# A change to a kernel

A Trainium2 kernel in raw Bass. Each change is traced through the code before it is run; then its result is given, and at the end why.

## The inputs

From the reference program:

~~~python
D_MODEL = 1024
BATCH = 1
SEQ = 512
DEPTH = 2
HEAD_DIM = 64
ROT_DIM = HEAD_DIM // 4
ROPE_THETA = 500000.0
BLOCK = 128
NORM_EPS = 1e-6
RWKV_HEADS = 6
RWKV_WIDTH = RWKV_HEADS * HEAD_DIM
DECAY_RANK = 64
ICL_RANK = 64
GN_EPS = 64e-5
DECAY_SCALE = math.exp(-0.5)
DSA_HEADS = 4
DSA_WIDTH = DSA_HEADS * HEAD_DIM
IDX_HEADS = 8
IDX_DIM = 32
IDX_ROT_DIM = IDX_DIM // 4
DSA_TOPK = 256
DIL_WINDOWS = (128, 512, 2048)
DIL_RATES = (1, 4, 16)
DIL_GROUPS = 3
DIL_HEADS_PER_GROUP = 2
DIL_HEADS = DIL_GROUPS * DIL_HEADS_PER_GROUP
DIL_WIDTH = DIL_HEADS * HEAD_DIM
MIX_WIDTH = RWKV_WIDTH + DSA_WIDTH + DIL_WIDTH
PLE_DIM = 256
RWKV_COLS = (RWKV_WIDTH, RWKV_WIDTH, RWKV_WIDTH, RWKV_WIDTH, DECAY_RANK, ICL_RANK)
RWKV_IN_WIDTH = 4 * RWKV_WIDTH + DECAY_RANK + ICL_RANK
DSA_COLS = (DSA_WIDTH, HEAD_DIM, HEAD_DIM, IDX_HEADS * IDX_DIM, IDX_DIM, IDX_HEADS, DSA_WIDTH)
DSA_IN_WIDTH = 2 * DSA_WIDTH + 2 * HEAD_DIM + IDX_HEADS * IDX_DIM + IDX_DIM + IDX_HEADS
def setup_inputs(seed=0):
    out = dict(first_inputs(seed))
    for name, value in second_inputs(seed + 1).items():
        if name != "x":
            out[name + "_2"] = value
    return out
def setup_inputs(seed=0):
    import zlib
    import numpy as np
    out = dict(_drawn_inputs(seed))
    spreads = {}
    factors = {'rwkv_k_k': 3.395,
     'rwkv_ln_g': 4.351,
     'rwkv_ln_b': 4.35,
     'ple_norm_g': 3.194,
     'norm1_w_2': 3.547,
     'q_norm_w_2': 8.0,
     'k_norm_w_2': 8.0,
     'dn_norm_w_2': 11.891,
     'norm2_w_2': 8.0}
    for name, (base, spread) in spreads.items():
        noise = np.random.default_rng([zlib.crc32(name.encode()), seed]).standard_normal(out[name].shape)
        drawn = base * np.exp(spread * noise) if base else spread * noise
        out[name] = __import__('jax').numpy.asarray(drawn.astype(out[name].dtype))
    for name, factor in factors.items():
        out[name] = (out[name] * factor).astype(out[name].dtype)
    return out
~~~

## The kernel

This version passes the check below. Parts that the changes do not touch are left out, as marked.

~~~python
import math
from contextlib import ExitStack, contextmanager
import numpy as np
import concourse.bass as bass
from concourse import mybir
F32 = mybir.dt.float32
U32 = mybir.dt.uint32
ALU = mybir.AluOpType
ACT = mybir.ActivationFunctionType
AX = mybir.AxisListType
P = 128
S = 512
D = 1024
KT = D // P
TT = S // P
DEPTH = 2
HD = 64
# ... lines 18 to 25 left out
NORM_EPS = 1e-6
# ... lines 27 to 32 left out
    parts = {}
# ... lines 34 to 118 left out
        self.ps, self.c, self.cols, self.last, self.table = ps, c, cols, last, None
# ... lines 120 to 135 left out
def phase(nc, ending=(), **counts):
# ... lines 137 to 156 left out
class Own:
    def __init__(self, eng, sem):
        self.eng, self.sem, self.n = eng, sem, 0
    def mark(self, ins):
        self.n += 1
        ins.then_inc(self.sem, 1)
        return self.n
    def step(self, ins):
        self.mark(ins)
        self.eng.wait_ge(self.sem, self.n)
    def settle(self):
        self.eng.wait_ge(self.sem, self.n)
# ... lines 169 to 174 left out
    with phase(nc, loaded=0) as (block, s):
        @block.sync
        def _(sp):
            for target, source in pairs:
                sp.dma_start(target, source).then_inc(s["loaded"], 16)
    return s["loaded"], 16 * len(pairs)
def norm(nc, M, src, gain, out, scratch=None, shift=None, source=None, params=None, meanwhile=None, bank=7):
# ... lines 182 to 184 left out
        rstd = buffer(nc, stack, "rstd", [P, P])
        with phase(nc, squared=0, summed=0, root_ready=0, inverse=0, spread=0, dve=0, shifted=0) as (block, s):
# ... lines 187 to 226 left out
def project(nc, M, weights, n, kt, src, unroll, finish, ready, ring=None):
    ps = M.ps
# ... lines 229 to 233 left out
        with phase(nc, landed=unroll, tile_done=unroll, bank_free=unroll) as (block, s):
            @block.sync
            def _(sp):
                for u in range(unroll):
                    sp.dma_start(ring[:, u], weights(u)).then_inc(s["landed"][u], 16)
                if rounds > 1:
                    with sp.Fori(1, rounds) as r:
                        for u in range(unroll):
                            sp.wait_ge(s["tile_done"][u], r)
                            sp.dma_start(ring[:, u], weights(r * unroll + u)).then_inc(s["landed"][u], 16)
# ... lines 244 to 254 left out
                        last.then_inc(s["tile_done"][u], 1)
            @block.scalar
            def _(act):
                for u in range(unroll):
                    act.sem_inc(s["bank_free"][u], 1)
                with act.Fori(0, rounds) as r:
                    for u in range(unroll):
                        act.wait_ge(s["tile_done"][u], r + 1)
                        finish(act, r * unroll + u, ps[:, u, :]).then_inc(s["bank_free"][u], 1)
# ... lines 264 to 273 left out
        self.multiplied = 0
# ... lines 275 to 298 left out
    def __init__(self, nc, M, tiles, kt, src, ring, slots, banks, landed=None, base=0):
        self.nc, self.ps, self.tiles, self.kt, self.src, self.banks = nc, M.ps, tiles, kt, src, banks
        self.ring, self.slots, self.landed, self.base = ring, slots, landed, base
        self.products = kt * len(tiles)
        self.multiplied = self.taken = self.requested = 0
    def attach(self, s):
        self.s = s
        self.landed = self.landed or s["side_landed"]
# ... lines 307 to 310 left out
    def request_early(self, sp, free=None):
# ... lines 312 to 316 left out
    def load(self, sp, first=0, last=None):
# ... lines 318 to 371 left out
        self.nc, self.M, self.z, self.jobs, self.kept, self.turned = nc, M, z, jobs, kept, turned
# ... lines 373 to 377 left out
        return sum(len(self.parts(i)) for i in range(j))
# ... lines 379 to 394 left out
        for j, (tile, _) in enumerate(self.jobs):
# ... lines 396 to 414 left out
        self.summed = upto
# ... lines 416 to 423 left out
def token_major(nc, M, weights, width, src, out, slices, ready, w=None, turn=None, early=None):
    ps = M.ps
# ... lines 426 to 428 left out
        with phase(nc, landed=0, tile_done=0, copied=0, **(Turning.SEMAPHORES if turn else {})) as (block, s):
# ... lines 430 to 432 left out
                def _(pool):
                    turn.scale(pool)
            @block.sync
            def _(sp):
                sp.dma_start(w[:, :, :], weights).then_inc(s["landed"], 16)
                if early:
                    early(sp)
                if turn:
                    turn.repeat_keys(sp)
# ... lines 442 to 450 left out
                    last.then_inc(s["tile_done"], 1)
# ... lines 452 to 454 left out
            def _(dve):
                for t in range(TT):
                    dve.wait_ge(s["tile_done"], t + 1)
                    nc.vector.tensor_copy(out[:, t, :], ps[:, 4 + t, 0:width]).then_inc(s["copied"], 1)
                    if turn:
                        turn.add(dve, (t + 1) * len(turn.jobs) // TT)
# ... lines 461 to 465 left out
def attention(nc, M, jobs, maxima, sums, side, beside=None, between=None, room=None, early=None):
    ps, n = M.ps, len(jobs)
# ... lines 468 to 473 left out
        minus_max, inverse = sb("minus_max", [P, 2, 2]), sb("inverse", [P, 2, 2])
        made_scores = lambda job: ps[:, 0:2, 0:job.keys]
        with phase(nc, side.landed, scores_ready=0, bank_free=0, max_ready=0, exp_done=0, probs_ready=0, transposed=0,
                   probs_t_ready=0, pv_done=0, out_done=0, dve=0, beside=0, between=0, **SideProjection.SEMAPHORES) as (block, s):
# ... lines 478 to 480 left out
            def _(sp):
                side.load(sp)
                if early:
                    early(sp)
            @block.gpsimd
            def _(pool):
                if beside:
                    beside(pool, s)
# ... lines 489 to 594 left out
def index_topk(nc, M, z, tok, bias, side, ada, c, raw_gate, following):
    ps = M.ps
    with ExitStack() as stack:
# ... lines 598 to 601 left out
        with phase(nc, scored=0, relu_done=0, added=0, c_ready=0, gate_ready=0, dve=0, **SideProjection.SEMAPHORES,
# ... lines 603 to 606 left out
            def _(sp):
                ada.load(sp, 0, ADA_SLOTS)
                side.load(sp, side.slots, side.slots + beside(0) // side.kt)
                for u in range(units):
                    if u + ADA_SLOTS < units:
                        ada.load(sp, u + ADA_SLOTS, u + ADA_SLOTS + 1)
                    side.load(sp, min(tiles, side.slots + beside(u) // side.kt), min(tiles, side.slots + beside(u + 1) // side.kt))
                following.request_early(sp, lambda sp, j: sp.wait_ge(s["side_done"], tiles + j - side.slots + 1))
            @block.tensor
            def _(pe):
                for g in range(6):
# ... lines 618 to 620 left out
                    for q in range(4):
                        rows = slice(32 * q, 32 * q + 32)
                        nc.tensor.matmul(ps[:, q, 0:(b + 1) * P], z[rows, A_IQ + pack, b * P:(b + 1) * P],
                                         z[rows, A_IK, 0:(b + 1) * P], start=True, stop=True,
                                         tile_position=(32 * q, 0)).then_inc(s["scored"], 1)
# ... lines 626 to 677 left out
def attention_branches(nc, M, h, y, w_attn, w_tok, w_rwkv, w_ada, ada_rows, raw, mixed_z, dg, maxima, sums, make_h):
    with ExitStack() as stack:
# ... lines 680 to 685 left out
        ring = sb("side_ring", [P, 4, KT, P])
# ... lines 687 to 690 left out
        early = 5
# ... lines 692 to 707 left out
                def _(dve):
                    nc.vector.memset(raw[:, :, 0:1], 0.0).then_inc(s["cleared"], 1)
# ... lines 710 to 720 left out
        for g in range(3):
            for t in range(TT):
                v0 = V_D0 if g == 0 else V_D1 + P * (g - 1)
                heads = lambda u: (tok[:, u, v0:v0 + HD], tok[:, u, v0 + HD:v0 + 2 * HD])
                if g == 0:
                    here, first = slice(t * P, (t + 1) * P), max(t - 1, 0)
# ... lines 727 to 762 left out
    ps = M.ps
# ... lines 764 to 779 left out
        with phase(nc, side.landed, moved=groups, eyes=0, lt_ready=0, t_ready=0, inv_ready=0, half_copied=0, made=0, product_used=0, dve=0,
                   **side.SEMAPHORES) as (block, s):
# ... lines 782 to 787 left out
            def _(sp):
                for g in range(groups):
                    for (_, here), (_, there) in zip(*here_there):
                        sp.dma_start(inv[there, g], lower[here, g]).then_inc(s["moved"][g], 16)
                side.load(sp)
                for g in range(groups):
                    sp.wait_ge(s["moved"][g], 32)
# ... lines 795 to 865 left out
def combine_and_prepare(nc, M, dg, od, maxima, sums, y, room, z, at, bt, kt_, bonus, end_decay, up, gates, side, raw, sbt, col):
    ps = M.ps
# ... lines 868 to 870 left out
    diag, first, top = room[:, 0:6, :], room[:, 6, :], room[:, 7, :]
# ... lines 872 to 874 left out
    with phase(nc, logs=0, diag_ready=0, group_spread=0, first_ready=0, centred=0, share_exp=0, combined=0,
               tanh_done=0, raised=0, sig_done=0, kk_made=0, squares=0, normed=0, root=0, inv_norm=0, kk_spread=0,
               kk_ready=0, log_ready=0, exps=0, scale_ready=0, rk_ready=0, rk_summed=0, stay_ready=0, gate_raw=0, gate_kept=0,
               gate_landed=2, gate_done=0, dve=0, **OWN_LANDED) as (block, s):
        gates.attach(dict(side_landed=s["gate_landed"], side_done=s["gate_done"], side_taken=s["gate_raw"]))
        side.attach(s)
        @block.sync
        def _(sp):
            gates.load(sp)
            side.load(sp)
# ... lines 885 to 904 left out
                nc.tensor.matmul(ps[32 * j:32 * j + 32, 3, :], M.c("head_rows"), tmp[:, j, :], start=True,
                                 stop=True).then_inc(s["normed"], 1)
# ... lines 907 to 910 left out
                nc.tensor.matmul(ps[:, kk_bank[j], :], M.c("head_spread")[w, :], norms[w, :], start=True,
                                 stop=True, tile_position=(32 * j, 0)).then_inc(s["kk_spread"], 1)
# ... lines 913 to 1021 left out
def rwkv_branch(nc, M, x, h, y, raw, z, dg, maxima, sums, up, w_gate, w_out, w_proj, p_layer, embedded, ple_gate, col):
    ps = M.ps
    with ExitStack() as outer:
# ... lines 1025 to 1035 left out
        add = lambda j: (w_out(j)[:, RP:KT, :], lambda dve, made: nc.vector.tensor_tensor(x[:, j, :], made, x[:, j, :], ALU.add))
        with ExitStack() as stack:
            sbt = lambda name, shape: buffer(nc, stack, name, shape)
            room = raw[:, :, :].rearrange("p j n -> p (j n)")[:, 0:KT * S].rearrange("p (j n) -> p j n", n=S)
            keep = lambda j: (w_gate(j), lambda act, made: nc.scalar.activation(raw[:, j, 1:S + 1], made, ACT.Copy))
            gates = SideProjection(nc, M, [keep(R_G + j) for j in range(RP)], KT, h, sbt("gate_ring", [P, 2, KT, P]), 2, (7,))
# ... lines 1042 to 1067 left out
                def _(sp):
                    side.request_early(sp)
                @block.scalar
                def _(act):
                    nc.scalar.activation(z[:, R_G:R_G + 3, :], z[:, R_G:R_G + 3, :], ACT.Silu).then_inc(s["gated"], 1)
# ... lines 1073 to 1102 left out
                def _(sp):
                    sp.dma_start(proj, w_proj[:, 0:BEFORE]).then_inc(s["embed_landed"], 16)
                    sp.dma_start(emb, p_layer).then_inc(s["embed_landed"], 16)
                    for j in range(KT):
                        sp.dma_start(held_out(j), w_out(j)[:, 0:RP, :]).then_inc(out_landed, 16)
                    sp.wait_ge(s["embed_landed"], 32)
# ... lines 1109 to 1141 left out
                def _(act):
                    for c in range(NCH):
                        act.wait_ge(s["y_made"], c + 1)
                        nc.scalar.activation(y[:, 0:RP, c * CH:(c + 1) * CH], part(3 + c % 2), ACT.Copy).then_inc(s["y_ready"], 1)
# ... lines 1146 to 1177 left out
def group_norm(nc, M, y, scale, offset, proj, emb, embedded):
    ps = M.ps
    sq, rstd = buffer(nc, None, "sq", [P, RP, S]), buffer(nc, None, "rstd", [P, S])
    with phase(nc, mean_made=0, centred=0, squared=0, var_made=0, eased=0, inv_ready=0, root=0, spread=0, weighed=0, scaled=0, y_done=0,
               embed_made=0, embed_kept=0) as (block, s):
        @block.tensor
        def _(pe):
# ... lines 1185 to 1193 left out
                nc.tensor.matmul(ps[32 * j:32 * j + 32, 3, :], M.c("head_rows"), sq[:, j, :], start=True, stop=True).then_inc(s["var_made"], 1)
# ... lines 1195 to 1197 left out
            for j in range(RP):
                w = slice(32 * j, 32 * j + 32)
                nc.tensor.matmul(ps[:, j, :], M.c("head_spread")[w, :], rstd[w, :], start=True, stop=True,
                                 tile_position=(32 * j, 0)).then_inc(s["spread"], 1)
# ... lines 1202 to 1243 left out
    ps = M.ps
    banks = (7, 3, 4, 5, 6, 0, 1, 2)
    with phase(nc, (landed,), tile_done=0, added=0) as (block, s):
# ... lines 1247 to 1258 left out
                        last.then_inc(s["tile_done"], 1)
        @block.vector
        def _(dve):
            for j, bank in enumerate(banks):
                dve.wait_ge(s["tile_done"], j + 1)
                nc.vector.tensor_tensor(x[:, j, :], ps[:, bank, :], x[:, j, :], ALU.add).then_inc(s["added"], 1)
    return s["added"], 0
def add_projection(nc, M, weights, n, kt, src, x, gain=None, ready=None, free=1, ring=None):
    ps = M.ps
    with ExitStack() as stack:
        if ring is None:
            ring = buffer(nc, stack, "weight_ring", [P, 4, kt, P])
        with phase(nc, landed=4, tile_done=0, added=0) as (block, s):
            @block.sync
            def _(sp):
                for j in range(n):
                    if j >= 4:
                        sp.wait_ge(s["tile_done"], j - 3)
                    sp.dma_start(ring[:, j % 4], weights(j)).then_inc(s["landed"][j % 4], 16)
# ... lines 1278 to 1288 left out
                    last.then_inc(s["tile_done"], 1)
            @block.vector
            def _(dve):
                for j in range(n):
                    dve.wait_ge(s["tile_done"], j + 1)
                    if gain is None:
                        ins = nc.vector.tensor_tensor(x[:, j, :], ps[:, j % 4, :], x[:, j, :], ALU.add)
                    else:
                        ins = nc.vector.scalar_tensor_tensor(out=x[:, j, :], in0=ps[:, j % 4, :], scalar=gain(j),
                                                             in1=x[:, j, :], op0=ALU.mult, op1=ALU.add)
                    ins.then_inc(s["added"], 1)
# ... lines 1300 to 1303 left out
    landed, amount = load(nc, (proj[:, :, :, :], w_proj), (emb[:, :, :], p_layer))
# ... lines 1305 to 1311 left out
    ps = M.ps
    with ExitStack() as stack:
        sb = lambda name, shape: buffer(nc, stack, name, shape)
        ring, gate = sb("weight_ring", [P, 4, KT, P]), sb("gate", [P, 2, S])
        with phase(nc, landed=4, tile_done=0, gated=0, scaled=0, added=0) as (block, s):
            @block.sync
            def _(sp):
                for j in range(KT):
                    if j >= 4:
                        sp.wait_ge(s["tile_done"], j - 3)
                    sp.dma_start(ring[:, j % 4], w_gate(j)).then_inc(s["landed"][j % 4], 16)
# ... lines 1323 to 1337 left out
                    last.then_inc(s["tile_done"], 1)
            @block.scalar
            def _(act):
                for j in range(KT):
                    act.wait_ge(s["tile_done"], j + 1)
                    if j >= 2:
                        act.wait_ge(s["added"], j - 1)
                    nc.scalar.activation(gate[:, j % 2, :], ps[:, j % 4, :], ACT.Sigmoid).then_inc(s["gated"], 1)
            @block.vector
            def _(dve):
                for j in range(KT):
                    dve.wait_ge(s["gated"], j + 1)
                    g = gate[:, j % 2, :]
                    made = embedded[:, j, :] if j < BEFORE else ps[:, 4 + j % 4, :]
                    nc.vector.tensor_tensor(g, made, g, ALU.mult).then_inc(s["scaled"], 1)
                    dve.wait_ge(s["scaled"], j + 1)
                    nc.vector.tensor_tensor(x[:, j, :], x[:, j, :], g, ALU.add).then_inc(s["added"], 1)
def modulation(nc, M, rows, mod, gains):
    ps = M.ps
    with phase(nc, turned=0, modulated=0, dve=0) as (block, s):
        @block.tensor
        def _(pe):
            for r in range(ADA_ROUNDS):
                for i in range(4):
                    last = nc.tensor.transpose(ps[:, r, i * P:(i + 1) * P], rows[:, r, i * P:(i + 1) * P], M.c("ident"))
            last.then_inc(s["turned"], 1)
# ... lines 1364 to 1375 left out
def head_norm(nc, M, z, n, share, eps, gain, ready=None, side=None):
    ps = M.ps
    packs = -(-n // 4)
    quarter = lambda j: slice(32 * (j % 4), 32 * (j % 4) + 32)
    rows = lambda b: slice(0, 32 * min(4, n - 4 * b))
    with ExitStack() as stack:
        scratch, rstd = buffer(nc, stack, "scratch", [P, 2, S]), buffer(nc, stack, "rstd", [P, packs, S])
        with phase(nc, squared=0, summed=0, inverse=0, root=0, spread=0, dve=0,
                   **(side.SEMAPHORES if side else {})) as (block, s):
# ... lines 1385 to 1387 left out
                def _(sp):
                    side.load(sp)
# ... lines 1390 to 1408 left out
                    nc.tensor.matmul(ps[quarter(j), j // 4, :], M.c("head_rows"), scratch[:, j % 2, :], start=True,
                                     stop=True).then_inc(s["summed"], 1)
# ... lines 1411 to 1416 left out
                    nc.tensor.matmul(ps[:, 2 + j % 4, :], M.c("head_spread")[quarter(j), :], rstd[quarter(j), j // 4, :],
                                     start=True, stop=True, tile_position=(32 * (j % 4), 0)).then_inc(s["spread"], 1)
# ... lines 1419 to 1431 left out
def normed_heads(nc, M, weights, order, w_v, src, ready, z, tok, rates, gain, tables, landed_tables, early):
    ps, n = M.ps, len(order)
    sums = 3
    quarter = lambda i: slice(32 * (i % 4), 32 * (i % 4) + 32)
    rows = lambda b: slice(0, 32 * min(4, n - 4 * b))
    packs = -(-n // 4)
    with ExitStack() as stack:
        sb = lambda name, shape: buffer(nc, stack, name, shape)
        ring, w = sb("weight_ring", [P, 3, KT, P]), sb("token_weights", [P, KT, P + 32])
        scratch, rstd, turned = sb("scratch", [P, 2, S]), sb("rstd", [P, packs, S]), sb("turned", [P, 2, S])
        with phase(nc, landed=3, v_landed=0, tile_done=0, kept=0, squared=0, summed=0, eased=0, inverse=0, root=0, spread=0,
                   normed=0, rotated=0, scaled=0, rot_used=0, added=0, v_done=0, v_kept=0) as (block, s):
            @block.sync
            def _(sp):
                for i in range(n):
                    if i >= 3:
                        sp.wait_ge(s["tile_done"], i - 2)
                    sp.dma_start(ring[:, i % 3], weights(order[i])).then_inc(s["landed"][i % 3], 16)
                    if i == 2:
                        sp.dma_start(w[:, :, :], w_v).then_inc(s["v_landed"], 16)
                early(sp)
            @block.tensor
            def _(pe):
# ... lines 1455 to 1470 left out
                def spread(i, bank):
# ... lines 1472 to 1512 left out
            def _(act):
# ... lines 1514 to 1520 left out
                def root(b):
# ... lines 1522 to 1536 left out
            def _(pool):
                pool.wait_ge(*landed_tables)
                for i in range(n):
                    pool.wait_ge(s["rotated"], i + 1)
                    nc.gpsimd.tensor_tensor(z[:, order[i], :], z[:, order[i], :], M.table("cos_axial"), ALU.mult).then_inc(s["scaled"], 1)
# ... lines 1542 to 1574 left out
def full_attention(nc, M, a, h, out, raw, convolved, rates, make_h, following):
    with ExitStack() as stack:
# ... lines 1577 to 1590 left out
                def _(dve):
                    dve.wait_ge(*landed)
                    nc.vector.memset(raw[:, :, 0:2], 0.0).then_inc(s["cleared"], 1)
                    nc.vector.memset(raw[:, :, S + 2:S + 4], 0.0).then_inc(s["cleared"], 1)
# ... lines 1595 to 1614 left out
        def convolve_odd(dve, s, taken, most):
            for _ in range(most):
# ... lines 1617 to 1622 left out
                else:
                    dve.wait_ge(s["between"], 5 * (j // 2) + i)
                    ins = nc.vector.scalar_tensor_tensor(out=convolved(j), in0=raw[:, j, i:i + S], scalar=conv[:, j, i:i + 1],
# ... lines 1626 to 1628 left out
def delta_net(nc, M, a, h, out, shared, inverses, key, gated, rates, room, gates, gate_landed):
    ps = M.ps
    JP = 4
    NB = 2 * JP
    halves = (slice(0, HD), slice(HD, P))
    with ExitStack() as outer:
# ... lines 1635 to 1640 left out
        with ExitStack() as stack:
# ... lines 1642 to 1649 left out
                    def _(act):
                        for tiles in (query, key[:, :, :], value):
                            nc.scalar.activation(tiles, tiles, ACT.Silu).then_inc(s["gated"], 1)
# ... lines 1653 to 1658 left out
            with phase(nc, made=0, copied=0, exps=0, act_in=0, g_ready=0, summed=0, cum_ready=0, dve=0,
# ... lines 1660 to 1662 left out
                def _(sp):
                    side.load(sp)
                @block.tensor
                def _(pe):
# ... lines 1667 to 1677 left out
                    nc.tensor.matmul(ps[:, 2, 0:2 * NCH * JP], M.c("head_ones"), gate[:, :, :, :].rearrange("p n d j -> p (n d j)"),
                                     start=True, stop=True).then_inc(s["summed"], 1)
                @block.scalar
                def _(act):
                    act.wait_ge(s["copied"], 4)
                    nc.scalar.activation(beta[:, :, :, :], raw_ba[:, 0], ACT.Sigmoid).then_inc(s["exps"], 1)
# ... lines 1684 to 1694 left out
                def _(dve):
# ... lines 1696 to 1714 left out
                    V.tensor_tensor(gate[:, :, :, :].rearrange("p n d j -> p n (d j)"), av,
                                    coef[:, :].unsqueeze(1).broadcast_to([P, NCH, 2 * JP]), ALU.mult).then_inc(s["g_ready"], 1)
                    dve.wait_ge(s["summed"], 1)
# ... lines 1718 to 1729 left out
            with phase(nc, rhs_ready=0, spread=0, q_exp=0, capped=0, exp_done=0, masked=0, by_beta=0, dve=0,
# ... lines 1731 to 1733 left out
                def _(sp):
                    side.load(sp)
                @block.tensor
                def _(pe):
                    for n in range(NCH):
                        pe.wait_ge(s["rhs_ready"], n + 1)
                        if n >= 2:
                            pe.wait_ge(s["q_exp"], n - 1)
                            pe.wait_ge(s["capped"], 2 * n - 2)
                        nc.tensor.matmul(ps[:, n % 2, :], M.c("head_ones"), rhs[:, n % 2].rearrange("p b t -> p (b t)"),
                                         start=True, stop=True).then_inc(s["spread"], 1)
                        side.multiply(pe, side.products * (n + 1) // NCH)
                @block.scalar
                def _(act):
                    for n in range(NCH):
                        act.wait_ge(s["spread"], n + 1)
                        nc.scalar.activation(block_of(q_dec, n), bank8(n % 2), ACT.Exp).then_inc(s["q_exp"], 1)
                        act.wait_ge(s["capped"], 2 * n + 2)
                        nc.scalar.activation(block_of(at, n), block_of(at, n), ACT.Exp).then_inc(s["exp_done"], 1)
                        nc.scalar.activation(block_of(low, n), block_of(low, n), ACT.Exp, scale=-1.0).then_inc(s["exp_done"], 1)
                        side.take(act, side.products * n // NCH // KT)
                    side.take(act, len(side.tiles))
# ... lines 1756 to 1767 left out
                def _(dve):
                    own = Own(dve, s["dve"])
                    for n in range(NCH):
                        c = per(cum, n).unsqueeze(2).broadcast_to([P, NB, CH])
                        if n >= 2:
                            dve.wait_ge(s["spread"], n - 1)
# ... lines 1774 to 1779 left out
            with phase(nc, made=0, taken=0, v_scaled=0, q_scaled=0, dve=0) as (block, s):
                bank4 = lambda i: ps[:, i, 0:JP * CH].rearrange("p (j t) -> p j t", j=JP)
                @block.tensor
                def _(pe):
                    for c in range(NCH):
                        if c >= 2:
                            pe.wait_ge(s["taken"], c - 1)
                            pe.wait_ge(s["v_scaled"], 2 * JP * (c - 1))
# ... lines 1788 to 1795 left out
                def _(act):
                    for c in range(NCH):
                        act.wait_ge(s["made"], c + 1)
                        for d, n in ((0, c), (1, NCH - 1 - c)):
                            for j in range(JP):
                                nc.scalar.activation(bv[:, n, d, j, :], bank4(4 * (c % 2) + 3)[:, j, :], ACT.Identity,
                                                     scale=beta[:, n, d, j:j + 1]).then_inc(s["v_scaled"], 1)
                @block.gpsimd
                def _(pool):
                    for n in range(NCH):
                        for d, c in ((0, n), (1, NCH - 1 - n)):
                            nc.gpsimd.tensor_tensor(q_dec[:, n, d], q_dec[:, n, d], chunk(query, c), ALU.mult).then_inc(s["q_scaled"], 1)
                    pool.wait_ge(s["q_scaled"], 2 * NCH)
                @block.vector
                def _(dve):
                    own = Own(dve, s["dve"])
                    for c in range(NCH):
# ... lines 1813 to 1821 left out
                        dve.sem_inc(s["taken"], 1)
        with ExitStack() as stack:
# ... lines 1824 to 1831 left out
            with phase(nc, x_made=0, scaled=0, x_ready=0, v_made=0, v_ready=0, state_made=0, kept_ready=0, state_ready=0,
# ... lines 1833 to 1835 left out
                def _(sp):
                    side.load(sp)
# ... lines 1838 to 1866 left out
                def _(act):
                    for n in range(NCH):
                        act.wait_ge(s["v_made"], n + 1)
                        if n >= 2:
                            act.wait_ge(s["o_made"], n - 1)
                        nc.scalar.activation(fresh[:, n % 2], bank(1), ACT.Copy).then_inc(s["v_ready"], 1)
                        side.take(act, n // 2)
                    side.take(act, JP)
                @block.vector
                def _(dve):
                    own = Own(dve, s["dve"])
                    V = nc.vector
                    V.memset(state[:, 0], 0.0).then_inc(s["state_ready"], 1)
                    for n in range(NCH):
                        k2 = n % 2
                        wide = lambda t: t[:, n].unsqueeze(3).broadcast_to([P, 2, JP, CH])
                        dve.wait_ge(s["x_made"], n + 1)
                        own.step(V.tensor_tensor(xs[:, k2], bank(0), wide(decay_in), ALU.mult))
                        V.tensor_tensor(xs[:, k2], xs[:, k2], bv[:, n], ALU.add).then_inc(s["x_ready"], 1)
                        if n < NCH - 1:
                            dve.wait_ge(s["state_ready"], n + 1)
                            own.step(V.tensor_tensor(kept[:, k2], state[:, k2], wide(decay_end), ALU.mult))
# ... lines 1889 to 1891 left out
                            V.tensor_tensor(state[:, 1 - k2], bank(2), kept[:, k2], ALU.add).then_inc(s["state_ready"], 1)
                        dve.wait_ge(s["o_made"], n + 1)
                        for d, c in ((0, n), (1, NCH - 1 - n)):
                            o = chunk(out, c)
                            if n < NCH // 2:
                                ins = V.tensor_copy(o, bank(3 + k2)[:, d])
                            else:
# ... lines 1899 to 1963 stand in the diff
    E, CAP = 16, 64
    with ExitStack() as stack:
        sb = lambda name, shape: buffer(nc, stack, name, shape)
        w, stat, best = sb("w_router", [P, KT, 32]), sb("stat", [P, TT]), sb("best", [E, 8])
        rank, taken, ones_row, strips = room[0:E, 0, :], room[0:E, 1, :], room[0:E, 2, :], room[:, 3, 0:P]
        with phase(nc, landed=0, strips_made=0, strips_copied=0, logits=0, centred=0, exp_done=0, aff_ready=0, turned=0,
                   slot_ready=0, slots_made=0, slot_copied=0, first_chosen=0, h_turned=0, h_copied=0, dve=0) as (block, s):
            @block.sync
            def _(sp):
                sp.dma_start(w[:, :, :], w_router).then_inc(s["landed"], 16)
# ... lines 1974 to 1980 left out
            def _(pe):
                pe.wait_ge(s["landed"], 16)
                for k in range(KT):
                    pe.wait_ge(ready[0], ready[1] + k + 1)
                    for q in range(TT):
                        last = nc.tensor.matmul(ps[32 * q:32 * q + 32, 4, 0:P], w[:, k, :], h[:, k, q * P:(q + 1) * P],
                                                start=(k == 0), stop=(k == KT - 1), tile_position=(0, 32 * q))
# ... lines 1988 to 2004 left out
            def _(act):
                act.wait_ge(s["strips_made"], 1)
                nc.scalar.activation(strips, ps[:, 4, 0:P], ACT.Copy).then_inc(s["strips_copied"], 1)
                act.wait_ge(s["centred"], 1)
                nc.scalar.activation(aff[:, :, :], aff[:, :, :], ACT.Exp).then_inc(s["exp_done"], 1)
                for k in range(KT):
                    act.wait_ge(s["h_turned"], k + 1)
                    nc.scalar.activation(tokens[:, :, k * P:(k + 1) * P], ps[:, k % 4, :].rearrange("p (t c) -> p t c", t=TT),
                                         ACT.Copy).then_inc(s["h_copied"], 1)
            @block.vector
            def _(dve):
# ... lines 2016 to 2024 left out
                own.step(V.reciprocal(stat[:, :], stat[:, :]))
                V.tensor_tensor(aff[:, :, :], aff[:, :, :], stat[:, :].unsqueeze(2).broadcast_to([P, TT, E]), ALU.mult).then_inc(s["aff_ready"], 1)
                dve.wait_ge(s["turned"], 1)
                own.step(V.tensor_copy(rank, ps[0:E, 6, :]))
                for _ in range(CAP // 8):
                    own.step(V.max(best[:, :], rank))
                    own.step(V.match_replace(out=rank, in_to_replace=best[:, :], in_values=rank, imm_value=-1.0))
                own.step(V.tensor_scalar(taken, rank, 0.0, None, ALU.is_lt))
                own.step(V.tensor_tensor_scan(rank, ones_row, taken, 0.0, ALU.mult, ALU.add))
                V.tensor_tensor(rank, rank, taken, ALU.mult).then_inc(s["slot_ready"], 1)
# ... lines 2035 to 2040 left out
def choose(nc, M, chosen, slot, t, first, last):
    n = last - first
    return nc.vector.tensor_tensor(chosen[:, t, first:last], M.c("slots").unsqueeze(1).broadcast_to([P, n, 64]),
                                   slot[:, t, first:last].unsqueeze(2).broadcast_to([P, n, 64]), ALU.is_equal)
PAIRS, UNITS, SLOTS = 8, 24, 12
TURNS = UNITS // SLOTS
def first_experts(nc, ring, w_expert, landed, busy, merge_taken, merge_done):
# ... lines 2048 to 2056 stand in the diff
    ps = M.ps
    E = 16
    one, two = slice(0, HD), slice(HD, P)
    with ExitStack() as stack:
        sb = lambda name, shape: buffer(nc, stack, name, shape)
        xe = sb("xe", [P, 2, KT, 64])
        flat = lambda first, tiles: room[:, first:first + tiles, :].rearrange("p k n -> p (k n)")
# ... lines 2064 to 2068 left out
        with phase(nc, used=SLOTS, x_ready=0, in_copied=0, turned=0, silu_done=0, act_ready=0, out_ready=0,
                   summed=0, added=0, gathered=0, all_chosen=0, weighted=0, back_turned=0, back_copied=0,
# ... lines 2071 to 2087 left out
            def _(pe):
# ... lines 2089 to 2105 left out
                def scatter(r):
                    pe.wait_ge(s["out_ready"], r)
                    for m in range(KT):
                        if m >= 2:
                            pe.wait_ge(s["added"], (r - 1) * KT + m - 1)
                        nc.tensor.matmul(ps[:, 4 + m % 2, :], made[:, m * P:(m + 1) * P],
                                         back[:, bass.ds(r - 1, 1), :].rearrange("p o n -> p (o n)"),
                                         start=True, stop=True).then_inc(s["summed"], 1)
                def pair(r, first=False, final=False):
                    def arrived(unit):
                        pe.wait_ge(landed[unit % SLOTS], r * (16 * TURNS) + 16 * (unit // SLOTS) + 16)
                    for ep in range(2):
# ... lines 2118 to 2122 left out
                        for kp in range(4):
                            pe.wait_ge(s["x_ready"], 1 if first and kp < 2 else r + 2)
# ... lines 2125 to 2173 left out
                for m in range(KT):
# ... lines 2175 to 2178 left out
                    nc.tensor.matmul(ps[:, m % 4, :], made[:, m * P:(m + 1) * P], back[:, PAIRS - 1, :],
                                     start=True, stop=True).then_inc(s["summed"], 1)
# ... lines 2181 to 2197 left out
            def _(dve):
# ... lines 2199 to 2203 left out
                def pair(r, first=False, final=False):
                    if not first:
                        for m in range(KT):
                            dve.wait_ge(s["summed"], r * KT + m + 1 - KT)
# ... lines 2208 to 2238 left out
                for m in range(KT):
                    dve.wait_ge(s["summed"], (PAIRS - 1) * KT + m + 1)
                    add(m, m % 4)
def second_block(nc, M, a, x, h, store, mod, gains, early, key, ada_rows, out):
    E = 16
# ... lines 2244 to 2248 left out
    attn, delta = store[:, 0:4, :], store[:, 4:8, :]
    spill = nc.dram_tensor("gates_before", (SPILLED, P, S), F32).ap()
    with ExitStack() as inner:
        matrices, gated = buffer(nc, inner, "matrices", [P, 2, KT * S]), buffer(nc, inner, "gated", [P, 4, S])
# ... lines 2253 to 2257 left out
        gate_room = delta.rearrange("p (u k) (b c) -> p u (k b) c", u=2, c=P)
        gates = [(a["w_merge2"][i // 2][:, KT * (i % 2):KT * (i % 2) + KT, :], spill[i]) for i in range(SPILLED)]
        gate_landed = held(nc, inner, "gate_landed", 2)
        def first_gates(sp):
            for i in range(2):
                sp.dma_start(gate_room[:, i], gates[i][0]).then_inc(gate_landed[i], 16)
        full_attention(nc, M, a, h, attn, raw, convolved, rates, make_h, first_gates)
        delta_net(nc, M, a, h, delta, matrices, inverses, key, gated, rates, gate_room, gates, gate_landed)
    early.close()
    with ExitStack() as inner:
        sbi = lambda name, shape: buffer(nc, inner, name, shape)
        back, aff, chosen, slot = (sbi("back", [P, PAIRS, S]), sbi("aff", [P, TT, E]), sbi("chosen", [P, TT, E, 64]),
                                   sbi("slot", [P, TT, E]))
        merged = back
# ... lines 2272 to 2284 stand in the diff
            h_copied, first_chosen = route(nc, M, a["w_router2"], h, ready, tokens, aff, chosen, slot, back)
            first_experts(nc, ring, a["w_expert2"], landed, busy, taken, multiplied)
            experts(nc, M, a["w_expert2"], tokens, chosen, aff, slot, extra[:, :], h, back, lambda j: mcol(5, j), x, out, ring, landed,
                    h_copied, first_chosen)
def program(nc, a, out):
    with ExitStack() as stack:
        sb = lambda name, shape: buffer(nc, stack, name, shape)
# ... lines 2292 to 2299 left out
        early = stack.enter_context(ExitStack())
        key = buffer(nc, early, "key", [P, 4, S])
# ... lines 2302 to 2310 left out
            def _(sp):
                sp.dma_start(consts[:, :], a["consts"]).then_inc(s["landed"], 16)
                sp.dma_start(x[:, :, :], a["x"]).then_inc(s["landed"], 16)
                sp.dma_start(last_cols[:, :], a["last_cols"]).then_inc(s["landed"], 16)
                sp.wait_ge(s["landed"], 48)
            @block.vector
            def _(dve):
                nc.vector.memset(ada_rows[:, :, :], 0.0).then_inc(s["cleared"], 1)
                dve.wait_ge(s["cleared"], 1)
# ... lines 2320 to 2350 left out
def layout(inp):
# ... lines 2352 to 2354 left out
    attn = np.concatenate([dsa + r(256), dsa + 256 + r(64), np.tile(dsa + 640 + r(32), 2), dil + r(768), dsa + 384 + r(256),
# ... lines 2356 to 2410 left out
~~~

## The check

Each version is built for the chip and then run in the instruction-level simulator with its race detector on. The run must end, and the outputs must be finite and agree with the reference within bounds. A version can fail by a data race, a semaphore race, a deadlock, NaN or inf, wrong values, a read of memory that it has not written, or a refusal by the build. The simulator fills memory that was never written with NaN and refuses most reads of bytes that still belong to an earlier tile. The race detector takes semaphore waits and drains, with what follows from them, as order. Queue order serves between TensorE's matmuls and transposes, except in the row-tile case below; on another engine it does not order a compute instruction's write after an earlier compute instruction's read, whatever the distance. It also counts as data races, when nothing orders them, two engines on one PSUM bank and 32-partition quadrant, reads included; two matmuls from different row tiles of one tiling mode into one bank and quadrant; and two Pool instructions in which different Q7 cores both read or both write the same 16 partitions, the cores being counted from each operand's start partition. A wait on an engine's compute instruction covers its earlier compute instructions. Most reads of SBUF or PSUM bytes last written under another tensor's name are refused, padding included.

## Change 1, to the kernel above

~~~diff
--- before.py
+++ after.py
@@ -1899,65 +1899,114 @@
                                 dve.wait_ge(s["o_ready"], 2 * (NCH // 2))
                                 ins = V.tensor_tensor(o, bank(3 + k2)[:, d], o, ALU.add)
                             ins.then_inc(s["o_ready"], 1)
-    head_norm(nc, M, lambda j: out[:, j, :], JP, 1.0 / HD, NORM_EPS, lambda j: M.last("dn_norm"))
-    with phase(nc, dve=0) as (block, s):
-        @block.vector
-        def _(dve):
-            Own(dve, s["dve"]).step(nc.vector.tensor_tensor(out, out, gated[:, :, :], ALU.mult))
 BEFORE_INVERSE, SPILLED = 10, 14
-def merge(nc, M, w_merge, h, attn, delta, merged, spill, ring, gates):
+def merge(nc, M, w_merge, h, attn, delta, gated, merged, spill, ring, gates, scratch, rstd):
     ps = M.ps
+    HEADS = 4
+    early = SPILLED // 2
     with ExitStack() as stack:
-        with phase(nc, landed=2, gates_back=2, tile_done=0, gated=0, taken=0, dve=0) as (block, s):
-            parts = [(0, k, h[:, k, :]) for k in range(8)] + [(1, 8 + k, h[:, k, :]) for k in range(8)] + [
-                (2, 16 + k, attn[:, k, :]) for k in range(4)] + [(3, 20 + k, delta[:, k, :]) for k in range(4)]
-            early = SPILLED // 2
-            first = lambda m: 16 if m < early else 0
+        with phase(nc, landed=KT, gates_back=2, squared=0, summed=0, inverse=0, root=0, spread=0, normed=0, delta_ready=0,
+                   attn_done=0, tile_done=0, gated=0, taken=0, dve=0) as (block, s):
+            room = lambda m: ring[:, m] if m < 6 else ring[:, 3] if m < early else ring[:, 0:3].rearrange("p u k c -> p (u k) c")
+            pair = lambda m: (0, 2, 4, 6, 0, 2, 0)[m]
+            lies_behind = {4: 1, 5: 2, 6: 5}
+            sum_bank, spread_bank = 0, (1, 4, 5, 0)
+            quarter = lambda j: slice(32 * j, 32 * j + 32)
             @block.sync
             def _(sp):
-                for m in range(KT):
+                for m in range(6):
+                    sp.dma_start(room(m), w_merge[m][:, 16:24]).then_inc(s["landed"][m], 16)
+                for m in range(early):
                     if m >= 2:
-                        sp.wait_ge(s["tile_done"], m - 1)
-                    sp.dma_start(ring[:, m % 2, first(m):24], w_merge[m][:, first(m):24]).then_inc(s["landed"][m % 2], 16)
-                    if m < early:
-                        if m >= 2:
-                            sp.wait_ge(s["taken"], m - 1)
-                        sp.dma_start(gates[:, m % 2], spill[2 * m:2 * m + 2].rearrange("g p n -> p g n")).then_inc(
-                            s["gates_back"][m % 2], 16)
+                        sp.wait_ge(s["taken"], m - 1)
+                    sp.dma_start(gates[:, m % 2], spill[2 * m:2 * m + 2].rearrange("g p n -> p g n")).then_inc(
+                        s["gates_back"][m % 2], 16)
+                    if m == 4:
+                        sp.wait_ge(s["tile_done"], 4)
+                        sp.dma_start(room(6), w_merge[6][:, 16:24]).then_inc(s["landed"][6], 16)
+                        sp.dma_start(room(7), w_merge[7]).then_inc(s["landed"][7], 16)
+            def by_attn(pe, m):
+                if m in lies_behind:
+                    pe.wait_ge(s["taken"], lies_behind[m])
+                pe.wait_ge(s["landed"][m], 16)
+                for k in range(4):
+                    last = nc.tensor.matmul(ps[:, pair(m), :], room(m)[:, k, :], attn[:, k, :], start=(k == 0), stop=(k == 3))
+                last.then_inc(s["attn_done"], 1)
+            def by_delta(pe, m):
+                for k in range(4):
+                    if m == 0:
+                        pe.wait_ge(s["delta_ready"], k + 1)
+                    last = nc.tensor.matmul(ps[:, pair(m) + 1, :], room(m)[:, 4 + k, :], delta[:, k, :], start=(k == 0),
+                                            stop=(k == 3))
+                last.then_inc(s["tile_done"], 1)
             @block.tensor
             def _(pe):
-                for m in range(KT):
-                    pe.wait_ge(s["landed"][m % 2], 16 * (m // 2) + 16)
-                    if m >= 2:
-                        pe.wait_ge(s["taken"], m - 1)
-                    for i, (bank, k, src) in enumerate(parts):
-                        if k < first(m):
-                            continue
-                        last = nc.tensor.matmul(ps[:, 4 * (m % 2) + bank, :], ring[:, m % 2, k, :], src,
-                                                start=(i == 0 or parts[i - 1][0] != bank),
-                                                stop=(i == 23 or parts[i + 1][0] != bank))
+                for j in range(HEADS):
+                    pe.wait_ge(s["squared"], j + 1)
+                    nc.tensor.matmul(ps[quarter(j), sum_bank, :], M.c("head_rows"), scratch[:, j % 2, :], start=True,
+                                     stop=True).then_inc(s["summed"], 1)
+                by_attn(pe, 1)
+                by_attn(pe, 3)
+                pe.wait_ge(s["root"], 1)
+                for j in range(HEADS):
+                    nc.tensor.matmul(ps[:, spread_bank[j], :], M.c("head_spread")[quarter(j), :], rstd[quarter(j), :],
+                                     start=True, stop=True, tile_position=(32 * j, 0)).then_inc(s["spread"], 1)
+                pe.wait_ge(s["normed"], HEADS)
+                by_attn(pe, 0)
+                by_delta(pe, 0)
+                by_delta(pe, 1)
+                by_attn(pe, 2)
+                by_delta(pe, 2)
+                by_delta(pe, 3)
+                for m in range(4, early):
+                    by_attn(pe, m)
+                    by_delta(pe, m)
+                for m in range(early, KT):
+                    pe.wait_ge(s["landed"][m], 16)
+                    pe.wait_ge(s["taken"], 4)
+                    for bank, first, count, src in ((4, 0, 8, h), (5, 8, 8, h), (6, 16, 4, attn), (7, 20, 4, delta)):
+                        for k in range(count):
+                            last = nc.tensor.matmul(ps[:, bank, :], room(m)[:, first + k, :], src[:, k, :], start=(k == 0),
+                                                    stop=(k == count - 1))
                     last.then_inc(s["tile_done"], 1)
             @block.scalar
             def _(act):
+                for j in range(HEADS):
+                    if j >= 2:
+                        act.wait_ge(s["summed"], j - 1)
+                    nc.scalar.activation(scratch[:, j % 2, :], delta[:, j, :], ACT.Square).then_inc(s["squared"], 1)
+                act.wait_ge(s["inverse"], 1)
+                nc.scalar.activation(rstd, rstd, ACT.Sqrt).then_inc(s["root"], 1)
                 for m in range(KT):
                     if m < early:
                         act.wait_ge(s["gates_back"][m % 2], 16 * (m // 2) + 16)
                         nc.scalar.activation(gates[:, m % 2], gates[:, m % 2], ACT.Sigmoid).then_inc(s["gated"], 1)
                         continue
                     act.wait_ge(s["tile_done"], m + 1)
-                    if m >= 2:
-                        act.wait_ge(s["taken"], m - 1)
-                    nc.scalar.activation(gates[:, m % 2], ps[:, 4 * (m % 2):4 * (m % 2) + 2, :], ACT.Sigmoid).then_inc(s["gated"], 1)
+                    act.wait_ge(s["taken"], m - 1)
+                    nc.scalar.activation(gates[:, m % 2], ps[:, 4:6, :], ACT.Sigmoid).then_inc(s["gated"], 1)
             @block.vector
             def _(dve):
                 own = Own(dve, s["dve"])
+                V = nc.vector
+                dve.wait_ge(s["summed"], HEADS)
+                own.step(V.tensor_scalar(rstd, ps[:, sum_bank, :], 1.0 / HD, NORM_EPS, ALU.mult, ALU.add))
+                V.reciprocal(rstd, rstd).then_inc(s["inverse"], 1)
+                for j in range(HEADS):
+                    dve.wait_ge(s["spread"], j + 1)
+                    V.scalar_tensor_tensor(out=delta[:, j, :], in0=delta[:, j, :], scalar=M.last("dn_norm"),
+                                           in1=ps[:, spread_bank[j], :], op0=ALU.mult, op1=ALU.mult).then_inc(s["normed"], 1)
+                for j in range(HEADS):
+                    dve.wait_ge(s["normed"], j + 1)
+                    V.tensor_tensor(delta[:, j, :], delta[:, j, :], gated[:, j, :], ALU.mult).then_inc(s["delta_ready"], 1)
                 for m in range(KT):
                     g = gates[:, m % 2]
+                    bank = pair(m) if m < early else 6
                     dve.wait_ge(s["gated"], m + 1)
                     if m < early:
                         dve.wait_ge(s["tile_done"], m + 1)
-                    own.step(nc.vector.tensor_tensor(g, ps[:, 4 * (m % 2) + 2:4 * (m % 2) + 4, :], g, ALU.mult))
-                    nc.vector.tensor_tensor(merged[:, m, :], g[:, 0, :], g[:, 1, :], ALU.add).then_inc(s["taken"], 1)
+                    own.step(V.tensor_tensor(g, ps[:, bank:bank + 2, :], g, ALU.mult))
+                    V.tensor_tensor(merged[:, m, :], g[:, 0, :], g[:, 1, :], ALU.add).then_inc(s["taken"], 1)
     return s["taken"], s["tile_done"]
 def route(nc, M, w_router, h, ready, tokens, aff, chosen, slot, room):
     ps = M.ps
@@ -2048,9 +2097,9 @@
     with phase(nc) as (block, s):
         @block.sync
         def _(sp):
+            sp.wait_ge(merge_done, KT)
             for i in range(SLOTS):
                 if i == busy:
-                    sp.wait_ge(merge_done, KT)
                     sp.wait_ge(merge_taken, KT)
                 sp.dma_start(ring[:, i], w_expert[0, i]).then_inc(landed[i], 16)
 def experts(nc, M, w_expert, tokens, chosen, aff, slot, extra, room, back, gain, x, out, ring, landed, h_copied, first_chosen):
@@ -2272,13 +2321,16 @@
         ring, extra = sbi("expert_ring", [P, SLOTS, 2, D]), sbi("weighted_last", [P, D])
         busy = SLOTS - 4
         lent = ring[:, busy:SLOTS].rearrange("p u k n -> p (u k n)")
-        merge_ring = lent[:, 0:6 * D].rearrange("p (u k c) -> p u k c", u=2, c=P)
+        merge_ring = lent[:, 0:6 * D].rearrange("p (u k c) -> p u k c", u=6, c=P)
+        norm_room = ring[:, busy - 1].rearrange("p u n -> p (u n)")
+        norm_scratch, norm_root = norm_room[:, 0:2 * S].rearrange("p (u n) -> p u n", u=2), norm_room[:, 2 * S:3 * S]
         merge_gates = lent[:, 6 * D:8 * D].rearrange("p (u g n) -> p u g n", u=2, g=2)
         out_ring = chosen[:, :, :, :].rearrange("p t e c -> p t (e c)").rearrange("p t (k c) -> p t k c", c=P)
         landed = [inner.enter_context(nc.semaphore(f"expert_landed_{i}")) for i in range(SLOTS)]
         tokens = store[:, 0:KT, :].rearrange("p (t k) n -> p t (k n)", t=TT)
         with together(nc):
-            taken, multiplied = merge(nc, M, a["w_merge2"], h, attn, delta, merged, spill, merge_ring, merge_gates)
+            taken, multiplied = merge(nc, M, a["w_merge2"], h, attn, delta, gated[:, :, :], merged, spill, merge_ring, merge_gates,
+                                      norm_scratch, norm_root)
             added = add_projection(nc, M, lambda j: a["w_o2"][j], KT, KT, merged, x, gain=lambda j: mcol(2, j), ready=(taken, 0),
                                    free=KT - 1, ring=out_ring)
             ready = norm(nc, M, x, lambda k: gains[:, 1, k:k + 1], h, shift=lambda k: mcol(3, k), source=added)
~~~

### Trace

1. Hunks in order.
- `delta_net` loses its closing `head_norm` on `out` and the phase multiplying `out` by `gated`.
- `merge` gains `gated`, `scratch`, `rstd`. It gets eight `landed` semaphores, new norm semaphores, six 8-slice rooms, and bank pairs 0/2/4/6 for tiles 0 to 6. Tile 7 uses banks 4 to 7.
- `first_experts` moves `sp.wait_ge(merge_done, KT)` ahead of the slot loop.
- `second_block` recasts `merge_ring` with `u=6`, lays norm scratch in expert slot 7, and passes `gated[:, :, :]`.

2. Shapes. `lent` is 4 slots of 2048 floats = 8192 = 8·D. `lent[:, 0:6 * D]` with u=6, c=128 gives k=8, which matches `w_merge[m][:, 16:24]`. Room 7 is `ring[:, 0:3]` flattened to 24 slices, matching the whole `w_merge[7]`. Gates at 6D..8D are unchanged. `norm_room` holds 2048 floats: scratch 0..1023, root 1024..1535. Everything fits.

3. Norm head. ACT squares delta 0 and 1; for j=2 it waits `summed` 1, for j=3 `summed` 2, so each scratch half is free before it is rewritten. PE writes `ps[quarter(j), 0, :]` for four quarters, so all 128 partitions of bank 0 exist. DVE waits `summed` 4, steps the scale, then runs the reciprocal into `inverse`. ACT waits for that, takes the root and increments `root`. Every edge has a wait. Operands are legal: one PSUM input per DVE instruction, fp32 SBUF outputs, and `M.last("dn_norm")` as the scalar.

4. Does a spread clobber the sums? Spread 3 goes to bank 0, which DVE read before `inverse`, and PE has waited `root` 1. Spreads 0 to 2 use banks 1, 4 and 5. The four row tiles therefore never share a bank. The attention products issued in between use banks 2 and 6. Then `pe.wait_ge(s["normed"], HEADS)` stands before tile 0 enters banks 0 and 1, so the DVE reads and row-tiled writes are complete.

5. In-place delta. ACT's squares read delta; DVE's first write follows `spread` 1, which follows `root` and all squares. The second pass waits `normed` j+1. PE's first use of delta k waits `delta_ready` k+1; after tile 0 all four are covered.

6. PSUM reuse by hand. Tiles 0, 1, 2, 3 occupy pairs 0-1, 2-3, 4-5, 6-7. Tile 4 returns to pair 0 after `taken` 1. Tile 5 returns to pair 2 after `taken` 2. Tile 6 uses pair 0 after `taken` 5, meaning tile 4 was consumed. Tile 7 fills 4 to 7 after `taken` 4, so tiles 2 and 3 are gone. ACT then reads 4-5 and DVE reads 6-7 after `gated` 8, which itself follows `tile_done` 8. No bank is shared by these two reads.

7. Can the sync queue jam? Six room loads need nothing. Gate loads 0 and 1 are free; 2, 3, 4 wait `taken` 1, 2, 3. At m=4 it then waits `tile_done` 4. Tiles 0 to 3 need only the first loads and the norm, not `taken`, so that arrives. Rooms 6 and 7 load over rooms 3 and 0..2, whose readers are all covered by `tile_done` 4. Gates 5 and 6 wait `taken` 4 and 5. Tile 6 needs `landed[6]` and `taken` 5, both available without tile 6. ACT at m=7 waits `taken` 6, freeing gate half 1. The sequence completes; the values are 7 for `gates_back` loads, 8 for `tile_done` and 8 for `taken`.

8. Add-projection handoff. It gets `ready=(taken, 0)` with `free=KT - 1`, and its DVE reads banks 0 to 3. Its PE waits are in left-out lines 1278 to 1288. If `free` is the `taken` count guarding those banks, 7 still suffices: tile 6 was the last in 0-1 and tile 5 the last in 2-3. `norm` uses bank 7 through `source=added`, and the products need merged tile 7, hence `taken` 8.

9. Is `gated` still alive? It is allocated on the first `inner`, which closes before `merge` is called. Its bytes can be covered by new buffers, but nothing moved them. The question is whether anything writes them before DVE reads. Offsets from `key`: new back 16384, aff 256, chosen 16384, slot 256, so the ring starts at 33280. Old `gated` lies 32768 past the start of `matrices`, which is at least 8192 past `key`: 40960 or more. So it is past `chosen`, which `out_ring` loads early, and within ring slots 0 onward. Slot 7 begins at 90624; reaching it needs more than 49664 bytes between `key` and `matrices`. The lines that would show other allocations there are left out.

10. Writers of those slots. Slots 0 to 7 are filled by `first_experts` after `sp.wait_ge(merge_done, KT)`, now before slot 0. `tile_done` 8 stands behind PE's wait on `delta_ready` 4, so all reads of `gated` have ended. The same wait covers scratch and root in slot 7. Without the move, slot 0 would race; with it, the edge exists. Slots 8 to 11 still also wait `merge_taken`.

11. Naming. The bytes of `gated` were last written as `gated` and are read as `gated`; no other name writes them beforehand under the layout of step 9. Scratch and root are written and read as the expert ring. Whether the builder objects to a released handle is not shown by any printed line. The Trainium skill does not say either.

12. Removed phases. With `head_norm` gone, the preceding delta phase's end must order `o_ready` writes before ACT's squares. `head_norm` was called with no `ready` argument, so its reads too depended on what the phase end gives; the phase body is left out. Spill stores are read back in `merge`; their waits are in unseen lines. Semaphores in this phase grow from 8 to 22; the full count cannot be formed, but 14 more against the 256 on the core, of which some are reserved, is modest.

13. Weighing. Inside `merge`, synchronisation, PSUM banks, shapes and queue progress close on printed lines. The riskiest access is DVE's read of the released `gated`; the hoisted `sp.wait_ge(merge_done, KT)` closes it against the expert loads. The remaining risk is its exact address, or a refusal of the old handle. The forecast is a pass.

Verdict before the run: it passes the check (chance of passing: 77 in 100).

### Result

The version passed the check.

## Why change 1 passed

A near version failed with a data race:

~~~text
PsumBankConflict: PSUM bank conflict (core 0): Activation READ(ps) and the earlier PE WRITE(ps) both use PSUM bank 0, partitions 0-31, and nothing orders them: the earlier instruction is PE instruction #8141 and engine Activation is only synchronized with PE instructions through #8140.
Prior Instruction I-16898 :  PE Matmult wait:S[taken_0_16649]>=7 out=[dt.float32@ps_set:[[4096, 128], [1, 512]]] in=[dt.float32@back_16622_set:[[4096, 128], [1, 512]], dt.float32@chosen_16624_set:[[4096, 128], [1, 128]]] start_tensor_calc=True stop_tensor_calc=False tile_size=(128, 128) tile_position=(0, 0) 
[cut]
~~~

From that version to this one:

~~~diff
--- before.py
+++ after.py
@@ -1909,5 +1909,6 @@
                    attn_done=0, tile_done=0, gated=0, taken=0, dve=0) as (block, s):
             room = lambda m: ring[:, m] if m < 6 else ring[:, 3] if m < early else ring[:, 0:3].rearrange("p u k c -> p (u k) c")
-            pair = lambda m: 2 * (m % 4)
+            pair = lambda m: (0, 2, 4, 6, 0, 2, 0)[m]
+            lies_behind = {4: 1, 5: 2, 6: 5}
             sum_bank, spread_bank = 0, (1, 4, 5, 0)
             quarter = lambda j: slice(32 * j, 32 * j + 32)
@@ -1926,6 +1927,6 @@
                         sp.dma_start(room(7), w_merge[7]).then_inc(s["landed"][7], 16)
             def by_attn(pe, m):
-                if m >= 4:
-                    pe.wait_ge(s["taken"], m - 3)
+                if m in lies_behind:
+                    pe.wait_ge(s["taken"], lies_behind[m])
                 pe.wait_ge(s["landed"][m], 16)
                 for k in range(4):
@@ -1963,6 +1964,6 @@
                 for m in range(early, KT):
                     pe.wait_ge(s["landed"][m], 16)
-                    pe.wait_ge(s["taken"], m - 1)
-                    for bank, first, count, src in ((0, 0, 8, h), (1, 8, 8, h), (2, 16, 4, attn), (3, 20, 4, delta)):
+                    pe.wait_ge(s["taken"], 4)
+                    for bank, first, count, src in ((4, 0, 8, h), (5, 8, 8, h), (6, 16, 4, attn), (7, 20, 4, delta)):
                         for k in range(count):
                             last = nc.tensor.matmul(ps[:, bank, :], room(m)[:, first + k, :], src[:, k, :], start=(k == 0),
@@ -1984,5 +1985,5 @@
                     act.wait_ge(s["tile_done"], m + 1)
                     act.wait_ge(s["taken"], m - 1)
-                    nc.scalar.activation(gates[:, m % 2], ps[:, 0:2, :], ACT.Sigmoid).then_inc(s["gated"], 1)
+                    nc.scalar.activation(gates[:, m % 2], ps[:, 4:6, :], ACT.Sigmoid).then_inc(s["gated"], 1)
             @block.vector
             def _(dve):
@@ -2001,5 +2002,5 @@
                 for m in range(KT):
                     g = gates[:, m % 2]
-                    bank = pair(m) if m < early else 2
+                    bank = pair(m) if m < early else 6
                     dve.wait_ge(s["gated"], m + 1)
                     if m < early:
~~~

The likeliest break is the handoff from `merge` to `add_projection`. That call has `ready=(taken, 0)` and `free=KT - 1`, and its products rotate through `ps[:, j % 4, :]`. The near message prints its first bank-0 product with `wait:S[taken_0_16649]>=7`, reading `back` and `chosen`, which are `merged` and `out_ring`.

`taken` 7 says that tile 6 was consumed. It says nothing of tile 7. The near version had tile 7 in banks 0 to 3, with ACT reading `ps[:, 0:2, :]`. ACT's wait on `tile_done` covered PE through #8140, and the next product, #8141, wrote bank 0 unordered with that read.

Now tile 7 uses `((4, 0, 8, h), (5, 8, 8, h), (6, 16, 4, attn), (7, 20, 4, delta))`, ACT reads `ps[:, 4:6, :]` and DVE reads from bank 6. The last users of banks 0 to 3 are tile 6 (0, 1) and tile 5 (2, 3), both finished at `taken` 7. In the other direction, tiles 2 and 3 leave banks 4 to 7 by `taken` 4, which PE awaits. `lies_behind = {4: 1, 5: 2, 6: 5}` matches the new pairs.

The deciding rule, bank × 32-partition quadrant with reads included, is in the check and the message. The PSUM page states it for the chip. The simulator pass settles nothing there.

The trace in hindsight. The forecast was right. Step 8 decided it: tile 6 last in banks 0 and 1, tile 5 last in 2 and 3, so `taken` 7 suffices. It rested on left-out waits; the near message prints that wait as 7. Step 13 instead ranked the read of `gated` as riskiest.

Step 9's 49664 holds when it is measured, like its other offsets, from the start of `key` to the start of `matrices`: `gated` is 4 × 512 × 4 = 8192 bytes long, and its end passes 90624 once that distance exceeds 90624 - 32768 - 8192 = 49664. Its offsets assume an allocation order in left-out lines.

Step 10 goes too far in "Without the move, slot 0 would race". By step 9 the old `gated` need not reach slot 0. If `together`, whose body is left out, keeps each engine's order, the sync queue also passes `add_projection`'s `sp.wait_ge(s["tile_done"], j - 3)` before the expert loads, and those products follow `merge`'s on PE. No printed run shows that the moved wait was needed.

Steps 11 and 12 left open the released handle and the order after the removed `head_norm`; the pass settles both for this checker, not for a chip.

To carry over. When a change moves accumulators to other PSUM banks, find what count the next phase's first product waits for, and check that every tile not covered by that count lies outside the banks it writes.
